# A change to a kernel

A Trainium2 kernel in Tile. Each change is traced through the code before it is run; then its result is given, and at the end why.

## The reference

~~~python
import jax, jax.numpy as jnp
from jax import lax
import numpy as np
D_MODEL = 1024
BATCH = 1
SEQ = 256
DEPTH = 2
CHUNK = 64
N_META = 16
CONV_WIDTH = 31
POOL_WINDOWS = (2, 4, 8, 16)
N_POOL_GROUPS = len(POOL_WINDOWS)
POOL_GROUP = D_MODEL // N_POOL_GROUPS
D_FF = 2816
N_EXPERTS = 8
TOP_K = 2
D_FF_EXPERT = 3584
N_MIX_A = (DEPTH + 1) // 2
N_MIX_B = DEPTH // 2
N_DENSE = (DEPTH + 1) // 2
N_MOE = DEPTH // 2
RMS_EPS = 1e-6
LN_EPS = 1e-5
kernel_name = "hybrid_conv_pool_moe_encoder"
def rms_norm(x, g):
    xf = x.astype(jnp.float32)
    y = xf * lax.rsqrt(jnp.mean(xf * xf, axis=-1, keepdims=True) + RMS_EPS)
    return y.astype(x.dtype) * g
def layer_norm(x, g, b):
    xf = x.astype(jnp.float32)
    mu = jnp.mean(xf, axis=-1, keepdims=True)
    var = jnp.mean(jnp.square(xf - mu), axis=-1, keepdims=True)
    y = (xf - mu) * lax.rsqrt(var + LN_EPS)
    return y.astype(x.dtype) * g + b
def conformer_conv(h, w_pw1, b_pw1, w_dw, b_dw, ln_g, ln_b, w_pw2, b_pw2):
    u = h @ w_pw1 + b_pw1
    a, gate = jnp.split(u, 2, axis=-1)
    u = a * jax.nn.sigmoid(gate)
    u = lax.conv_general_dilated(
        u, w_dw[:, None, :].astype(u.dtype),
        window_strides=(1,), padding=((CONV_WIDTH - 1, 0),),
        dimension_numbers=("NWC", "WIO", "NWC"),
        feature_group_count=D_MODEL) + b_dw
    u = jax.nn.silu(layer_norm(u, ln_g, ln_b))
    return u @ w_pw2 + b_pw2
def multiscale_pool(h, w_group, scale):
    B, L, _ = h.shape
    hg = h.reshape(B, L, N_POOL_GROUPS, POOL_GROUP).astype(jnp.float32)
    pos = jnp.arange(L)
    outs = []
    for gi, w in enumerate(POOL_WINDOWS):
        xg = hg[:, :, gi, :]
        cs = jnp.cumsum(xg, axis=1)
        cs_shift = jnp.pad(cs, ((0, 0), (w, 0), (0, 0)))[:, :L]
        count = jnp.minimum(pos + 1, w).astype(jnp.float32)[None, :, None]
        outs.append((cs - cs_shift) / count - xg)
    pooled = jnp.stack(outs, axis=2).astype(h.dtype)
    mixed = jnp.einsum("blgc,gcd->blgd", pooled, w_group)
    return mixed.reshape(B, L, D_MODEL) * scale
def swiglu(h, w_gate, w_up, w_down):
    return (jax.nn.silu(h @ w_gate) * (h @ w_up)) @ w_down
def moe_swiglu(h, w_router, e_gate, e_up, e_down):
    logits = (h @ w_router).astype(jnp.float32)
    top_vals, top_idx = lax.top_k(logits, TOP_K)
    top_w = jax.nn.softmax(top_vals, axis=-1)
    combine = jnp.sum(jax.nn.one_hot(top_idx, N_EXPERTS, dtype=jnp.float32)
                      * top_w[..., None], axis=-2).astype(h.dtype)
    y = jnp.zeros_like(h)
    for e in range(N_EXPERTS):
        y = y + combine[..., e:e + 1] * swiglu(h, e_gate[e], e_up[e], e_down[e])
    return y
def setup_inputs(seed: int = 0) -> dict:
    key = jax.random.key(seed)
    ks = iter(jax.random.split(key, 32))
    D = D_MODEL
    def nrm(shape, fan_in):
        return jax.random.normal(next(ks), shape, jnp.float32) * (fan_in ** -0.5)
    def gain(shape):
        return 1.0 + 0.05 * jax.random.normal(next(ks), shape, jnp.float32)
    def bias(shape):
        return 0.02 * jax.random.normal(next(ks), shape, jnp.float32)
    return {
        "x": jax.random.normal(next(ks), (BATCH, SEQ, D), jnp.float32),
        "meta_tokens": jax.random.normal(next(ks), (N_META, D), jnp.float32),
        "conv_w_pw1": nrm((N_MIX_A, D, 2 * D), D),
        "conv_b_pw1": bias((N_MIX_A, 2 * D)),
        "conv_w_dw": nrm((N_MIX_A, CONV_WIDTH, D), CONV_WIDTH),
        "conv_b_dw": bias((N_MIX_A, D)),
        "conv_ln_g": gain((N_MIX_A, D)),
        "conv_ln_b": bias((N_MIX_A, D)),
        "conv_w_pw2": nrm((N_MIX_A, D, D), D),
        "conv_b_pw2": bias((N_MIX_A, D)),
        "pool_w_group": nrm((N_MIX_B, N_POOL_GROUPS, POOL_GROUP, POOL_GROUP), POOL_GROUP),
        "pool_scale": gain((N_MIX_B, D)),
        "ffn_w_gate": nrm((N_DENSE, D, D_FF), D),
        "ffn_w_up": nrm((N_DENSE, D, D_FF), D),
        "ffn_w_down": nrm((N_DENSE, D_FF, D), D_FF),
        "moe_w_router": nrm((N_MOE, D, N_EXPERTS), D),
        "moe_w_gate": nrm((N_MOE, N_EXPERTS, D, D_FF_EXPERT), D),
        "moe_w_up": nrm((N_MOE, N_EXPERTS, D, D_FF_EXPERT), D),
        "moe_w_down": nrm((N_MOE, N_EXPERTS, D_FF_EXPERT, D), D_FF_EXPERT),
        "mix_norm_g": gain((DEPTH, D)),
        "ffn_norm_g": gain((DEPTH, D)),
        "final_norm_g": gain((D,)),
    }
def reference(x, meta_tokens,
              conv_w_pw1, conv_b_pw1, conv_w_dw, conv_b_dw, conv_ln_g, conv_ln_b,
              conv_w_pw2, conv_b_pw2,
              pool_w_group, pool_scale,
              ffn_w_gate, ffn_w_up, ffn_w_down,
              moe_w_router, moe_w_gate, moe_w_up, moe_w_down,
              mix_norm_g, ffn_norm_g, final_norm_g):
    B = x.shape[0]
    meta = jnp.broadcast_to(meta_tokens[None].astype(x.dtype), (B, N_META, D_MODEL))
    h = jnp.concatenate([meta, x], axis=1)
    for i in range(DEPTH):
        j = i // 2
        hn = rms_norm(h, mix_norm_g[i])
        if i % 2 == 0:
            h = h + conformer_conv(hn, conv_w_pw1[j], conv_b_pw1[j], conv_w_dw[j],
                                   conv_b_dw[j], conv_ln_g[j], conv_ln_b[j],
                                   conv_w_pw2[j], conv_b_pw2[j])
        else:
            h = h + multiscale_pool(hn, pool_w_group[j], pool_scale[j])
        hn = rms_norm(h, ffn_norm_g[i])
        if i % 2 == 0:
            h = h + swiglu(hn, ffn_w_gate[j], ffn_w_up[j], ffn_w_down[j])
        else:
            h = h + moe_swiglu(hn, moe_w_router[j], moe_w_gate[j], moe_w_up[j], moe_w_down[j])
    h = h[:, N_META:]
    return rms_norm(h, final_norm_g)
_drawn_inputs = setup_inputs
def setup_inputs(seed=0):
    import zlib
    import numpy as np
    out = dict(_drawn_inputs(seed))
    spreads = {}
    factors = {'conv_ln_b': 3.159}
    for name, (base, spread) in spreads.items():
        noise = np.random.default_rng([zlib.crc32(name.encode()), seed]).standard_normal(out[name].shape)
        drawn = base * np.exp(spread * noise) if base else spread * noise
        out[name] = __import__('jax').numpy.asarray(drawn.astype(out[name].dtype))
    for name, factor in factors.items():
        out[name] = (out[name] * factor).astype(out[name].dtype)
    return out
~~~

## The kernel

This version passes the check below. Parts that the changes do not touch are left out, as marked.

~~~python
import numpy as np
import concourse.bass as bass
import concourse.tile as tile
from concourse import mybir
F32 = mybir.dt.float32
F32R = mybir.dt.float32r
I32 = mybir.dt.int32
U32 = mybir.dt.uint32
AF = mybir.ActivationFunctionType
OP = mybir.AluOpType
PSUM = bass.MemoryType.PSUM
D = 1024
SEQ = 256
META = 16
T = SEQ + META
KC = D // 128
TAPS = 31
DFF = 2816
FC = DFF // 128
FH = FC // 2
NE = 8
DFE = 3584
FT = DFE // 512
WINDOWS = (2, 4, 8, 16)
RMS_EPS = 1e-6
LN_EPS = 1e-5
RAW, RAW_BUFS = 2048, 9
UNIT, W_BUFS = 1024, 6
PE_TAPS = ((4, 7), (5, TAPS), (6, TAPS), (7, TAPS))
DG = 8
ABOUT = 5
SECOND_AT = (4, 1)
POOL_AFTER = (2, 4, 6, 7)
COLS = {}
# ... lines 35 to 40 left out
NSMALL = _o
class Weights:
    def __init__(self, nc, raw_pool, hi_pool, lo_pool, tiles):
        self.nc, self.raw_pool, self.hi_pool, self.lo_pool = nc, raw_pool, hi_pool, lo_pool
        self.tiles, self.units = tiles, []
        for i, (_, sizes) in enumerate(tiles):
            s = 0
            for n in sizes:
                self.units.append((i, s, n))
                s += n
        self.raw, self.done, self.ahead = {}, {}, W_BUFS
        self.loaded = self.n_hi = self.n_lo = self.used = self.freed = 0
    def load(self, parts=False):
        if self.loaded == len(self.tiles):
            return
        src, sizes = self.tiles[self.loaded]
        t = self.raw_pool.tile([128, RAW], F32, name="raw")
        s = 0
        for n in sizes if parts else [sum(sizes)]:
            self.nc.sync.dma_start(t[:, s:s + n], src[:, s:s + n])
            s += n
        self.raw[self.loaded] = t
        self.loaded += 1
    def hi(self, upto=None):
        end = min(self.freed + self.ahead, len(self.units))
        while self.n_hi < (end if upto is None else min(end, upto)):
            i, s, n = self.units[self.n_hi]
            hi = self.hi_pool.tile([128, UNIT], F32R, name="w_hi")
            lo = self.lo_pool.tile([128, UNIT], F32R, name="w_lo")
            self.nc.scalar.copy(hi[:, :n], self.raw[i][:, s:s + n])
            self.done[self.n_hi] = (hi[:, :n], lo[:, :n])
            self.n_hi += 1
    def lo(self):
        while self.n_lo < self.n_hi:
            i, s, n = self.units[self.n_lo]
            hi, lo = self.done[self.n_lo]
            self.nc.vector.tensor_sub(lo, self.raw[i][:, s:s + n], hi.bitcast(F32))
            self.n_lo += 1
            if self.n_lo == len(self.units) or self.units[self.n_lo][0] != i:
                del self.raw[i]
                self.load()
    def next(self):
        self.used += 1
        assert self.used <= self.n_lo
        return self.done.pop(self.used - 1)
    def release(self, n=1):
        self.freed += n
        self.hi()
def body(tc, xT, w_pw1, w_pw2, w_gu, w_dn, w_pool, m_gate, m_up, m_down, small, final_g, out):
    from contextlib import ExitStack
    nc = tc.nc
    PE, ACT, DVE, POOL = nc.tensor, nc.scalar, nc.vector, nc.gpsimd
    ctx = ExitStack()
    def pool(stack, name, bufs=1, **kw):
        return stack.enter_context(tc.tile_pool(name=name, bufs=bufs, reuse_waits="tile", **kw))
    ctx.enter_context(tc.manual_schedule())
    consts = pool(ctx, "consts")
# ... lines 98 to 100 left out
    sm = consts.tile([128, NSMALL], F32)
    nc.scalar.dma_start(sm, small)
    def col(name, i):
        return sm[:, COLS[name]][:, i:i + 1]
# ... lines 105 to 108 left out
    tmp = pool(dense, "tmp", 2, side="right")
    h = hp.tile([128, KC, T], F32, name="h")
# ... lines 111 to 125 left out
    def moe_tile(w, i):
        e, f = steps[i]
        for p in range(2):
            tiles.append((w[e, f, p], [1024, 1024]))
# ... lines 130 to 135 left out
    W = Weights(nc, raw_pool, hi_pool, lo_pool, tiles)
    for i in range(RAW_BUFS):
        W.load(parts=i < 2)
    diff = consts.tile([128, SEQ], F32)
    POOL.iota(diff, pattern=[[1, SEQ]], base=0, channel_multiplier=-1,
              allow_small_or_imprecise_dtypes=True)
    diff_m = consts.tile([META, META], F32)
    POOL.iota(diff_m, pattern=[[1, META]], base=META, channel_multiplier=-1,
              allow_small_or_imprecise_dtypes=True)
    slots = consts.tile([128, 128], F32)
    POOL.iota(slots, pattern=[[1, 128]], base=0, channel_multiplier=0,
              allow_small_or_imprecise_dtypes=True)
    mean = consts.tile([128, 128], F32)
    DVE.memset(mean, 1.0 / D)
    avg = consts.tile([128, 128], F32)
    DVE.memset(avg, 1.0 / 128)
    neg_avg = consts.tile([128, 128], F32)
    DVE.memset(neg_avg, -1.0 / 128)
    ones = consts.tile([128, 128], F32)
    DVE.memset(ones, 1.0)
    eps = consts.tile([128, 2], F32)
    DVE.memset(eps[:, 0:1], RMS_EPS)
    DVE.memset(eps[:, 1:2], LN_EPS)
    ident = consts.tile([128, 128], F32)
    DVE.tensor_scalar(ident, diff[:, :128], 0.0, None, op0=OP.is_equal)
    before = consts.tile([128, 128], F32)
    DVE.tensor_scalar(before, diff[:, :128], 0.0, None, op0=OP.is_gt)
    wr = consts.tile([128, KC, NE], F32)
    spare = consts.tile([128, 1], F32)
    def table(func):
        ACT.activation(spare, eps[:, 0:1], func)
    def rsqrt(dst, ms, e, scratch, n, p=128):
        ev = RMS_EPS if e == 0 else LN_EPS
        s = scratch.tile([p, n], F32, name="rs_s", bufs=1)
        ACT.activation(s, ms, AF.Sqrt, bias=eps[:p, e:e + 1])
        r0 = scratch.tile([p, n], F32, name="rs_r", bufs=1)
        DVE.reciprocal(r0, s)
        t1 = scratch.tile([p, n], F32, name="rs_t", bufs=1)
        DVE.scalar_tensor_tensor(t1, r0, -0.5, r0, op0=OP.mult, op1=OP.mult)
        DVE.scalar_tensor_tensor(t1, ms, ev, t1, op0=OP.add, op1=OP.mult)
        DVE.scalar_tensor_tensor(dst, t1, 1.5, r0, op0=OP.add, op1=OP.mult)
    def mm3(ps, w, x, first, last):
        PE.matmul(ps, lhsT=w[0], rhs=x[0], start=first, stop=False)
        PE.matmul(ps, lhsT=w[0], rhs=x[1], start=False, stop=False)
        PE.matmul(ps, lhsT=w[1], rhs=x[0], start=False, stop=last)
    xh = act.tile([128, KC, T], F32R, name="xh")
    xl = act.tile([128, KC, T], F32R, name="xl")
    rstd = act.tile([128, T], F32, name="rstd")
    ssq = act.tile([128, T], F32, name="ssq")
    def split(hi, lo, src):
        ACT.copy(hi, src)
        DVE.tensor_sub(lo, src, hi.bitcast(F32))
    def scaled_hi(k, src, g):
        ACT.activation(xh[:, k], src, AF.Copy, scale=g)
    def scaled_lo(k, src, g):
        DVE.scalar_tensor_tensor(xl[:, k], src, g, xh[:, k].bitcast(F32), op0=OP.mult,
                                 op1=OP.subtract)
    def blocks(w, n):
        return [t.rearrange("p (k m) -> p k m", k=n) for t in w]
    def column(psum, behind, x=(xh, xl)):
        ps = psum.tile([128, T], F32, name="mm")
        wh, wl = blocks(W.next(), KC)
        for k in range(KC):
            mm3(ps, (wh[:, k], wl[:, k]), (x[0][:, k], x[1][:, k]), k == 0, k == KC - 1)
        W.release()
        behind(ps)
        W.lo()
    def square(src, **kw):
        sq = tmp.tile([128, T], F32, name="sq", bufs=3)
        ACT.activation(sq, src, AF.Square, **kw)
        return sq
    def add_square(total, m, src):
        if m == 0:
            ACT.activation(total, src, AF.Square)
        else:
            DVE.tensor_add(total, total, square(src))
    def add_mean(ps, n, x):
        PE.matmul(ps, lhsT=mean, rhs=x, start=(n == 0), stop=(n == KC - 1))
    with ExitStack() as cs:
# ... lines 215 to 217 left out
        psum = pool(cs, "cps", 5, space=PSUM)
        pstat = pool(cs, "cst", 1, space=PSUM)
        u = cv.tile([128, KC, TAPS - 1 + T], F32, name="u")
        v = cv.tile([128, KC, T], F32, name="v")
# ... lines 222 to 229 left out
        ms = pstat.tile([128, T], F32, name="ms")
# ... lines 231 to 253 left out
        def build_diags():
            if not pe_taps:
                return
            group = pe_taps.pop(0)
            t = dg_pool.tile([128, DG, 128], F32, name="dg")
            for i, (c, j) in enumerate(group):
                ACT.activation(t[:, i], ident, AF.Copy, scale=col("w_dw", c * TAPS + j))
            diags.append((group, t))
        sig = {}
        def glu_gate(c, ps):
            if c == 0:
                W.lo()
                for k in range(KC):
                    add_mean(ms, k, v[:, k])
                rsqrt(rstd, ms, 0, tmp, T)
            a = tmp.tile([128, T], F32, name="hn")
            DVE.tensor_mul(a, ps, rstd)
            sig[c] = tmp.tile([128, T], F32, name="sig")
            ACT.activation(sig[c], a, AF.Sigmoid, bias=col("b_pw1", KC + c))
        def glu(c, ps):
            b = tmp.tile([128, T], F32, name="hn")
            DVE.tensor_mul(b, ps, rstd)
            DVE.scalar_tensor_tensor(u[:, c, TAPS - 1:], b, col("b_pw1", c), sig.pop(c), op0=OP.add,
                                     op1=OP.mult)
# ... lines 278 to 287 left out
        mu = pstat.tile([128, T], F32, name="mu")
        msq = pstat.tile([128, T], F32, name="ms")
        z0 = cv.tile([128, T], F32, name="z0")
        z = lambda c: z0 if c == ABOUT else v[:, c]
        cm, n_sum, shifted = [], [0], []
        def shift():
            while cm and done:
                c = done.pop(0)
                DVE.tensor_sub(z(c), v[:, c], cm[0])
                shifted.append((c, square(z(c))))
        def sums():
            while shifted:
                c, sq = shifted.pop(0)
                add_mean(msq, n_sum[0], sq)
                add_mean(mu, n_sum[0], z(c))
                n_sum[0] += 1
        pc = {}
        while diags:
            group, t = diags.pop(0)
            for i, (c, j) in enumerate(group):
                if j == 0:
                    pc[c] = psum.tile([128, T], F32, name="mm")
# ... lines 310 to 323 left out
            if ABOUT in done and not cm:
                cm.append(pstat.tile([128, T], F32, name="cm"))
# ... lines 326 to 337 left out
        sh = sx.tile([128, KC, T], F32R, name="sh")
        slo = sx.tile([128, KC, T], F32R, name="slo")
        d2 = tmp.tile([128, T], F32, name="hn")
        ACT.activation(d2, mu, AF.Square)
        var = tmp.tile([128, T], F32, name="sig")
# ... lines 343 to 345 left out
        dr = cv.tile([128, T], F32, name="dr")
        DVE.tensor_mul(dr, mu, rstd)
        s = None
        for k in range(KC + 1):
            prev = s
            if k < KC:
                n = tmp.tile([128, T], F32, name="hn")
                DVE.tensor_mul(n, z(k), rstd)
                DVE.tensor_sub(n, n, dr)
                s = tmp.tile([128, T], F32, name="sig")
# ... lines 356 to 358 left out
        def mixed(m, ps):
            DVE.scalar_tensor_tensor(h[:, m], ps, col("b_pw2", m), h[:, m], op0=OP.add, op1=OP.add)
            scaled_hi(m, h[:, m], col("ffn_g0", m))
            scaled_lo(m, h[:, m], col("ffn_g0", m))
            add_square(ssq, m, h[:, m])
        ws = [blocks(W.next(), KC) for _ in range(4)]
        ps4 = [psum.tile([128, T], F32, name="mm") for _ in range(4)]
# ... lines 366 to 378 left out
    h3 = h[:, :, META:]
    toks = ((0, META, 128), (1, META + 128, 128), (2, 0, META))
    po = pool(dense, "po", side="right")
    y_t = po.tile([128, 2, D], F32, name="y_t")
    y_m = po.tile([META, D], F32, name="y_m")
    band = po.tile([128, 4, SEQ], F32R, name="band")
    band_m = po.tile([META, 4, META], F32R, name="band_m")
    def make_band(dst, diff, n, scratch):
        c0 = scratch.tile([n[0], n[1]], F32, name="b0", bufs=1)
        eq = scratch.tile([n[0], n[1]], F32, name="b1", bufs=1)
        DVE.tensor_scalar(eq, diff, 0.0, None, op0=OP.is_equal)
        for i, w in enumerate(WINDOWS):
            DVE.tensor_scalar(c0, diff, 0.0, 1.0 / w, op0=OP.is_ge, op1=OP.mult)
            DVE.scalar_tensor_tensor(c0, diff, float(w), c0, op0=OP.is_lt, op1=OP.mult)
            DVE.tensor_sub(dst[:, i], c0, eq)
    with ExitStack() as cs:
        ff = pool(cs, "ff", side="right")
        psum = pool(cs, "fps", 3, space=PSUM)
        pstat = pool(cs, "fst", 1, space=PSUM)
        ppool = pool(cs, "fpt", 2, space=PSUM)
        gh = ff.tile([128, FH, T], F32R, name="gh")
        gl = ff.tile([128, FH, T], F32R, name="gl")
        ms = pstat.tile([128, T], F32, name="ms")
        sl = {}
        def gate(s, f, ps):
            if s == 0 and f == 0:
                PE.matmul(ms, lhsT=mean, rhs=ssq, start=True, stop=True)
                rsqrt(rstd, ms, 0, tmp, T)
            a = tmp.tile([128, T], F32, name="hn")
            DVE.tensor_mul(a, ps, rstd)
            sl[f] = tmp.tile([128, T], F32, name="sig")
            ACT.activation(sl[f], a, AF.Silu)
        def up(f, ps):
            b = tmp.tile([128, T], F32, name="hn")
            DVE.tensor_mul(b, ps, rstd)
            DVE.tensor_mul(b, b, sl.pop(f))
            split(gh[:, f], gl[:, f], b)
        st = pstat.tile([128, 3], F32, name="st")
        def pool_sums():
            for b, t0, n in toks:
                PE.matmul(st[:n, b:b + 1], lhsT=ssq[:, t0:t0 + n], rhs=mean[:, 0:1], start=True,
                          stop=True)
        def pool_products(g):
            wh, wl = blocks(W.next(), 2)
            pt = ppool.tile([128, 2, 256], F32, name="pt")
            pm = ppool.tile([META, 256], F32, name="pm", bufs=1)
            for b, t0, n in toks:
                ps = pm if b == 2 else pt[:, b]
                for c in range(2):
                    k = 2 * g + c
                    x = (xh[:, k, t0:t0 + n], xl[:, k, t0:t0 + n])
                    mm3(ps, x, (wh[:, c], wl[:, c]), c == 0, c == 1)
            W.release()
            d = slice(g * 256, g * 256 + 256)
            ACT.copy(y_t[:, :, d], pt)
            ACT.copy(y_m[:, d], pm)
            W.lo()
        for s in range(2):
# ... lines 437 to 447 left out
            for m in range(KC):
                ps = psum.tile([128, T], F32, name="mm")
                for k0, n in ((0, 6), (6, 5)):
                    wh, wl = blocks(W.next(), n)
                    for k in range(n):
                        mm3(ps, (wh[:, k], wl[:, k]), (gh[:, k0 + k], gl[:, k0 + k]),
                            k0 + k == 0, k0 + k == FH - 1)
                    W.release()
                    if k0 == 0:
                        W.lo()
                DVE.tensor_add(h[:, m], ps, h[:, m])
                if s == 1:
                    g = col("mix_g1", m)
                    scaled_hi(m, h[:, m], g)
                    scaled_lo(m, h[:, m], g)
                    add_square(ssq, m, h[:, m])
                W.lo()
                if s == 1 and m in POOL_AFTER[:-1]:
                    pool_products(POOL_AFTER.index(m))
        pool_products(3)
        pool_sums()
        rst = po.tile([128, 3], F32, name="rst")
        for p, c in ((128, slice(0, 2)), (META, slice(2, 3))):
            rsqrt(rst[:p, c], st[:p, c], 0, ff, c.stop - c.start, p)
    res = pool(ctx, "res")
    xth = res.tile([128, 2, D], F32R, name="xth")
    xtl = res.tile([128, 2, D], F32R, name="xtl")
    rc = res.tile([128, 2, NE, 2], F32, name="rc")
    posm = res.tile([128, 2, NE], F32, name="posm")
    cnt_i = res.tile([128, 1], I32, name="cnt_i")
    rt = pool(ctx, "rt")
    with ExitStack() as cs:
        yp = pool(cs, "yp", side="right")
        psum = pool(cs, "pps", 2, space=PSUM)
        ptr = pool(cs, "ptr", 4, space=PSUM)
        pacc = pool(cs, "pacc", 1, space=PSUM)
        yh, yl = (t.rearrange("p k t -> p (k t)")[:, :2 * D].rearrange("p (b d) -> p b d", b=2)
                  for t in (xh, xl))
        ymh = yp.tile([META, D], F32R, name="ymh")
        yml = yp.tile([META, D], F32R, name="yml")
        lgT = pacc.tile([NE, SEQ], F32, name="lgT")
        tr = {}
        def weigh(d):
            d = slice(d * 512, d * 512 + 512)
            for hi, lo, src, r in ((yh[:, 0, d], yl[:, 0, d], y_t[:, 0, d], rst[:, 0:1]),
                                   (yh[:, 1, d], yl[:, 1, d], y_t[:, 1, d], rst[:, 1:2]),
                                   (ymh[:, d], yml[:, d], y_m[:, d], rst[:META, 2:3])):
                ACT.activation(hi, src, AF.Copy, scale=r)
                DVE.scalar_tensor_tensor(lo, src, r, hi.bitcast(F32), op0=OP.mult, op1=OP.subtract)
        def window(m):
            d = slice(m * 128, m * 128 + 128)
            g = m // 2
            ps = psum.tile([128, SEQ], F32, name="po")
            PE.matmul(ps, lhsT=yh[:, 0, d], rhs=band[:, g], start=True, stop=False)
            PE.matmul(ps, lhsT=yl[:, 0, d], rhs=band[:, g], start=False, stop=False)
            PE.matmul(ps[:, 128:], lhsT=yh[:, 1, d], rhs=band[:, g, :128], start=False, stop=False)
            PE.matmul(ps[:, 128:], lhsT=yl[:, 1, d], rhs=band[:, g, :128], start=False, stop=False)
            PE.matmul(ps[:, :META], lhsT=ymh[:, d], rhs=band_m[:, g], start=False, stop=False)
            PE.matmul(ps[:, :META], lhsT=yml[:, d], rhs=band_m[:, g], start=False, stop=True)
            DVE.scalar_tensor_tensor(h3[:, m], ps, col("pool_scale", m), h3[:, m],
                                     op0=OP.mult, op1=OP.add)
        def to_tokens(m):
            PE.matmul(lgT, lhsT=wr[:, m], rhs=h3[:, m], start=(m == 0), stop=(m == KC - 1))
            for t in range(2):
                if m % 4 == 0:
                    tr[t] = ptr.tile([128, 512], F32, name="tr")
                PE.transpose(tr[t][:, m % 4 * 128:(m % 4 + 1) * 128],
                             h3[:, m, t * 128:(t + 1) * 128], ident)
        def token_split(half):
            s = slice(half * 512, half * 512 + 512)
            for t in range(2):
                split(xth[:, t, s], xtl[:, t, s], tr[t])
        def token_squares(half):
            for t in range(2):
                ACT.activation(tr[t], tr[t], AF.Square, accum_out=sq4[:, half, t:t + 1])
        sq4 = rt.tile([128, 2, 2], F32, name="sq4")
        weigh(0)
        for m in range(KC + 1):
            if m == 2:
                weigh(1)
            if m < KC:
                window(m)
            if m:
                to_tokens(m - 1)
            if m == 4:
                token_split(0)
                token_squares(0)
        lgs = rt.tile([NE, SEQ], F32, name="lgs")
        DVE.tensor_copy(lgs, lgT)
        pl = psum.tile([128, 2, NE], F32, name="po")
        for t in range(2):
            PE.transpose(pl[:, t], lgs[:, t * 128:(t + 1) * 128], ident[:NE, :NE])
        lg = rt.tile([128, 2, NE], F32, name="lg")
        DVE.tensor_copy(lg, pl)
        m8 = rt.tile([128, 2, 8], F32, name="m8")
        ix = rt.tile([128, 2, 8], U32, name="ix")
        ixf = rt.tile([128, 2, 8], F32, name="ixf")
        for t in range(2):
            DVE.max(m8[:, t], lg[:, t])
            DVE.max_index(ix[:, t], m8[:, t], lg[:, t])
        DVE.tensor_copy(ixf, ix)
        oh = rt.tile([128, 2, 2, NE], F32, name="oh")
        sel = rt.tile([128, 2, NE], F32, name="sel")
        for t in range(2):
            for r in range(2):
                DVE.tensor_scalar(oh[:, t, r], slots[:, :NE], ixf[:, t, r:r + 1], None,
                                  op0=OP.is_equal)
        DVE.tensor_add(sel, oh[:, :, 0], oh[:, :, 1])
        pp = psum.tile([128, 3, NE], F32, name="po")
        PE.matmul(pp[:, 0], lhsT=before, rhs=sel[:, 0], start=True, stop=True)
        PE.matmul(pp[:, 1], lhsT=before, rhs=sel[:, 1], start=True, stop=False)
        PE.matmul(pp[:, 1], lhsT=ones, rhs=sel[:, 0], start=False, stop=True)
        PE.matmul(pp[:, 2], lhsT=ones, rhs=sel[:, 0], start=True, stop=False)
        PE.matmul(pp[:, 2], lhsT=ones, rhs=sel[:, 1], start=False, stop=True)
        token_split(1)
        DVE.scalar_tensor_tensor(posm, pp[:, 0:2], 1.0, sel, op0=OP.add, op1=OP.mult)
        DVE.tensor_scalar(posm, posm, -1.0, None, op0=OP.add)
        token_squares(1)
        mst = rt.tile([128, 2], F32, name="mst")
        mxc = rt.tile([128, 1], F32, name="mxc")
        DVE.reduce_max(mxc, pp[:, 2], axis=mybir.AxisListType.X)
        DVE.tensor_copy(cnt_i, mxc)
    def factors_of_tokens():
        DVE.tensor_add(mst, sq4[:, 0], sq4[:, 1])
        DVE.tensor_scalar(mst, mst, 1.0 / D, None, op0=OP.mult)
        rst = rt.tile([128, 2], F32, name="rst3")
        rsqrt(rst, mst, 0, rt, 2)
        dl = rt.tile([128, 2], F32, name="dl")
        DVE.tensor_sub(dl, m8[:, :, 1], m8[:, :, 0])
        DVE.tensor_mul(dl, dl, rst)
        ex = rt.tile([128, 2], F32, name="ex")
        ACT.activation(ex, dl, AF.Exp)
        den = rt.tile([128, 2], F32, name="den")
        DVE.tensor_scalar(den, ex, 1.0, None, op0=OP.add)
        wt = rt.tile([128, 2, 2], F32, name="wt")
        DVE.reciprocal(wt[:, :, 0], den)
        DVE.tensor_mul(wt[:, :, 1], wt[:, :, 0], ex)
        for t in range(2):
            DVE.tensor_scalar(rc[:, t, :, 0], oh[:, t, 0], wt[:, t, 0:1], None, op0=OP.mult)
            DVE.scalar_tensor_tensor(rc[:, t, :, 0], oh[:, t, 1], wt[:, t, 1:2], rc[:, t, :, 0],
                                     op0=OP.mult, op1=OP.add)
            DVE.tensor_copy(rc[:, t, :, 1], rst[:, t:t + 1].to_broadcast([128, NE]))
        table(AF.Silu)
# ... lines 591 to 593 left out
    yacc = acc.tile([128, 2, D], F32, name="yacc")
    grow = acc.tile([128, D], F32, name="grow")
    nc.scalar.dma_start(grow, bass.AP(tensor=final_g.tensor, offset=final_g.offset,
                                      ap=[[0, 128], [1, D]]))
    def assign(P, e, base):
        for t in range(2):
            if base:
                DVE.tensor_scalar(P[:, t], slots, float(base), posm[:, t, e:e + 1], op0=OP.add,
                                  op1=OP.is_equal)
            else:
                DVE.tensor_scalar(P[:, t], slots, posm[:, t, e:e + 1], None, op0=OP.is_equal)
    def gather(e, pm, tiles, base):
        P, xgh, xgl, PT, cr = tiles
        def features(kk):
            ps = pm.tile([128, 512], F32, name="m")
# ... lines 609 to 622 left out
        def factors():
            ps = pm.tile([128, 512], F32, name="m")
            for t in range(2):
                PE.transpose(ps[:, t * 128:(t + 1) * 128], P[:, t].bitcast(F32), ident)
            for t in range(2):
                PE.matmul(ps[:, 256:258], lhsT=P[:, t].bitcast(F32), rhs=rc[:, t, e],
                          start=(t == 0), stop=(t == 1))
            ACT.copy(PT, ps[:, :256])
            DVE.tensor_copy(cr, ps[:, 256:258])
        return ([lambda: assign(P, e, base)]
                + [lambda kk=kk: features(kk) for kk in range(0, KC, 2)] + [factors])
    def scatter(py, PT, cr, pm, ws):
        yh = ws.tile([128, D], F32R, name="yh", bufs=1)
        yl = ws.tile([128, D], F32R, name="yl", bufs=1)
        def weigh(s):
            ACT.activation(yh[:, s], py[:, s], AF.Copy, scale=cr[:, 0:1])
            DVE.scalar_tensor_tensor(yl[:, s], py[:, s], cr[:, 0:1], yh[:, s].bitcast(F32),
                                     op0=OP.mult, op1=OP.subtract)
        def add(t, s):
            ps = pm.tile([128, 512], F32, name="m")
            PE.matmul(ps, lhsT=PT[:, t * 128:(t + 1) * 128], rhs=yh[:, s], start=True, stop=False)
            PE.matmul(ps, lhsT=PT[:, t * 128:(t + 1) * 128], rhs=yl[:, s], start=False, stop=True)
            DVE.tensor_add(yacc[:, t, s], ps, yacc[:, t, s])
        ss = [slice(0, 512), slice(512, 1024)]
        return ([lambda s=s: weigh(s) for s in ss] + [lambda: None]
                + [lambda t=t, s=s: add(t, s) for t in range(2) for s in ss])
    with ExitStack() as cs:
# ... lines 650 to 653 left out
        pm = pool(cs, "mpm", 2, space=PSUM)
        experts, side = {}, []
        def beside():
            W.release()
            if side:
                side.pop(0)()
            W.lo()
        def expert_tiles():
            return (ws.tile([128, 2, 128], F32R, name="P"),
                    ws.tile([128, KC, 128], F32R, name="xgh"),
                    ws.tile([128, KC, 128], F32R, name="xgl"),
                    ws.tile([128, 256], F32R, name="PT"), ws.tile([128, 2], F32, name="cr"))
        def flip_tiles():
            return (ws.tile([128, 512], F32R, name="hh"), ws.tile([128, 512], F32R, name="hl"))
        spares = {}
        def start_expert(e):
            tiles = spares.pop("expert", None) or expert_tiles()
            experts[e] = tiles[1:]
            return gather(e, pm, tiles, 0)
        def project(ps, e, mid=None):
            xgh, xgl = experts[e][:2]
            for k in range(KC):
                if k % 2 == 0:
                    wh, wl = blocks(W.next(), 2)
                if k == 4 and mid:
                    mid()
                PE.matmul(ps, lhsT=xgh[:, k], rhs=wh[:, k % 2], start=(k == 0), stop=False)
                PE.matmul(ps, lhsT=xgl[:, k], rhs=wh[:, k % 2], start=False, stop=False)
                PE.matmul(ps, lhsT=xgh[:, k], rhs=wl[:, k % 2], start=False, stop=(k == KC - 1))
                if k % 2 and k < KC - 1:
                    beside()
        def flip(h_t, tiles=None):
            ps = pm.tile([128, 512], F32, name="m")
            for j in range(4):
                PE.transpose(ps[:, j * 128:(j + 1) * 128], h_t[:, j * 128:(j + 1) * 128], ident)
            hh, hl = tiles or flip_tiles()
            split(hh, hl, ps)
            return hh, hl
        def down(py, hh, hl, f, half_done=None):
            for i in range(8):
                s, j = divmod(i, 4)
# ... lines 695 to 706 left out
        def second_groups():
# ... lines 708 to 712 left out
            sl = ws.tile([128, 512], F32, name="sl")
            with tc.If(count > 128), ExitStack() as cs:
                wp = pool(cs, "ow", 1)
                ht = wp.tile([128, 512], F32, name="ht", bufs=1)
                def products(ps, xs, src, first=True, last=True):
                    w = wp.tile([128, 512], F32, name="w", bufs=2)
                    nc.sync.dma_start(w, src)
                    for i, x in enumerate(xs):
                        PE.matmul(ps, lhsT=x.bitcast(F32), rhs=w, start=first and i == 0,
                                  stop=last and i == len(xs) - 1)
                for e in range(NE):
                    for piece in gather(e, pm, tiles, 128):
                        piece()
                    py = py_pool.tile([128, D], F32, name="py")
                    for f in range(FT):
                        pg = pg_pool.tile([128, 512], F32, name="pg")
                        pu = pu_pool.tile([128, 512], F32, name="pu")
# ... lines 730 to 745 left out
        pieces = start_expert(0)
        for piece in pieces[:-1]:
            piece()
        factors_of_tokens()
        pieces[-1]()
# ... lines 751 to 755 left out
        for e, f in steps:
            if (e, f) == steps[-1]:
                W.ahead = 3
            pg = pg_pool.tile([128, 512], F32, name="pg")
# ... lines 760 to 762 left out
            sl = ws.tile([128, 512], F32, name="sl")
# ... lines 764 to 766 left out
            pu = pu_pool.tile([128, 512], F32, name="pu")
            project(pu, e)
            ht = ws.tile([128, 512], F32, name="ht")
# ... lines 770 to 774 left out
            if prev:
# ... lines 776 to 780 left out
                if pf == 0:
                    py = py_pool.tile([128, D], F32, name="py")
# ... lines 783 to 789 left out
        pieces = scatter(py, *experts.pop(NE - 1)[2:], pm, ws)
        sq = ws.tile([128, 2, 2], F32, name="sq", bufs=1)
        r = ws.tile([128, 2], F32, name="r", bufs=1)
        o = [ws.tile([128, D], F32, name="o", tag="xgh") for _ in range(2)]
        def half_done(s):
            pieces[s]()
            c = slice(s * 512, s * 512 + 512)
            for t in range(2):
                pieces[3 + 2 * t + s]()
                ACT.activation(o[t][:, c], yacc[:, t, c], AF.Square, accum_out=sq[:, s, t:t + 1])
# ... lines 800 to 832 left out
    wr = i["moe_w_router"][0].reshape(KC, 128, NE).transpose(1, 0, 2).reshape(128, KC * NE)
    parts = {"b_pw1": chunks(i["conv_b_pw1"][0]), "w_dw": dw, "b_dw": chunks(i["conv_b_dw"][0]),
             "ln_g": chunks(i["conv_ln_g"][0]), "ln_b": chunks(i["conv_ln_b"][0]),
             "b_pw2": chunks(i["conv_b_pw2"][0]), "mix_g0": chunks(i["mix_norm_g"][0]),
             "mix_g1": chunks(i["mix_norm_g"][1]), "ffn_g0": chunks(i["ffn_norm_g"][0]),
             "ffn_g1": chunks(i["ffn_norm_g"][1]), "pool_scale": chunks(i["pool_scale"][0]),
             "w_router": wr}
# ... lines 840 to 842 left out
def kernel(**inputs):
    import concourse.bacc as bacc
    from concourse.bass_utils import run_bass_kernel_spmd
    nc = bacc.Bacc("TRN2", target_bir_lowering=False, num_devices=1)
    arrays = layout({n: np.asarray(v) for n, v in inputs.items()})
    aps = {n: nc.dram_tensor(n, a.shape, mybir.dt.from_np(a.dtype), kind="ExternalInput").ap()
           for n, a in arrays.items()}
    out = nc.dram_tensor("out_0", (SEQ, D), F32, kind="ExternalOutput").ap()
    with tile.TileContext(nc) as tc:
        body(tc, out=out, **aps)
    r = run_bass_kernel_spmd(nc, [arrays], core_ids=[0])
    return r.results[0]["out_0"].reshape(1, SEQ, D)
~~~

## The check

Each version is built for the chip and then run in the instruction-level simulator with its race detector on. The run must end, and the outputs must be finite and agree with the reference within bounds. A version can fail by a data race, a semaphore race, a deadlock, NaN or inf, wrong values, a read of memory that it has not written, or a refusal by the build. The simulator fills memory that was never written with NaN and refuses most reads of bytes that still belong to an earlier tile. Tile gives a tile its slot at its first write; tiles of one tag take their slots in the order in which the code first writes them, while other ready work may be reordered; a deadlock over slots is found when the kernel is built.

## Change 1, to the kernel above

~~~diff
--- before.py
+++ after.py
@@ -4,6 +4,7 @@
 from concourse import mybir
 F32 = mybir.dt.float32
 F32R = mybir.dt.float32r
+BF16 = mybir.dt.bfloat16
 I32 = mybir.dt.int32
 U32 = mybir.dt.uint32
 AF = mybir.ActivationFunctionType
@@ -143,7 +144,7 @@
     POOL.iota(diff_m, pattern=[[1, META]], base=META, channel_multiplier=-1,
               allow_small_or_imprecise_dtypes=True)
     slots = consts.tile([128, 128], F32)
-    POOL.iota(slots, pattern=[[1, 128]], base=0, channel_multiplier=0,
+    POOL.iota(slots, pattern=[[1, 128]], base=1, channel_multiplier=0,
               allow_small_or_imprecise_dtypes=True)
     mean = consts.tile([128, 128], F32)
     DVE.memset(mean, 1.0 / D)
@@ -151,15 +152,15 @@
     DVE.memset(avg, 1.0 / 128)
     neg_avg = consts.tile([128, 128], F32)
     DVE.memset(neg_avg, -1.0 / 128)
-    ones = consts.tile([128, 128], F32)
+    ones = consts.tile([128, 128], BF16)
     DVE.memset(ones, 1.0)
     eps = consts.tile([128, 2], F32)
     DVE.memset(eps[:, 0:1], RMS_EPS)
     DVE.memset(eps[:, 1:2], LN_EPS)
     ident = consts.tile([128, 128], F32)
     DVE.tensor_scalar(ident, diff[:, :128], 0.0, None, op0=OP.is_equal)
-    before = consts.tile([128, 128], F32)
-    DVE.tensor_scalar(before, diff[:, :128], 0.0, None, op0=OP.is_gt)
+    upto = consts.tile([128, 128], BF16)
+    DVE.tensor_scalar(upto, diff[:, :128], 0.0, None, op0=OP.is_ge)
     wr = consts.tile([128, KC, NE], F32)
     spare = consts.tile([128, 1], F32)
     def table(func):
@@ -415,24 +416,21 @@
             split(gh[:, f], gl[:, f], b)
         st = pstat.tile([128, 3], F32, name="st")
         def pool_sums():
-            for b, t0, n in toks:
-                PE.matmul(st[:n, b:b + 1], lhsT=ssq[:, t0:t0 + n], rhs=mean[:, 0:1], start=True,
+            for b, t0, _ in toks:
+                PE.matmul(st[:, b:b + 1], lhsT=ssq[:, t0:t0 + 128], rhs=mean[:, 0:1], start=True,
                           stop=True)
-        def pool_products(g):
+        def pool_products(g, between=None):
             wh, wl = blocks(W.next(), 2)
-            pt = ppool.tile([128, 2, 256], F32, name="pt")
-            pm = ppool.tile([META, 256], F32, name="pm", bufs=1)
-            for b, t0, n in toks:
-                ps = pm if b == 2 else pt[:, b]
-                for c in range(2):
-                    k = 2 * g + c
+            ps = [ppool.tile([128, 256], F32, name="pt") for _ in range(2)]
+            ps.append(ppool.tile([META, 256], F32, name="pm", bufs=1))
+            for c in range(2):
+                k = 2 * g + c
+                for b, t0, n in toks:
                     x = (xh[:, k, t0:t0 + n], xl[:, k, t0:t0 + n])
-                    mm3(ps, x, (wh[:, c], wl[:, c]), c == 0, c == 1)
-            W.release()
-            d = slice(g * 256, g * 256 + 256)
-            ACT.copy(y_t[:, :, d], pt)
-            ACT.copy(y_m[:, d], pm)
-            W.lo()
+                    mm3(ps[b], x, (wh[:, c], wl[:, c]), c == 0, c == 1)
+                if c == 0 and between:
+                    between()
+            return ps
         for s in range(2):
             for f in range(FH):
                 column(psum, lambda ps: gate(s, f, ps))
@@ -452,23 +450,47 @@
                     for k in range(n):
                         mm3(ps, (wh[:, k], wl[:, k]), (gh[:, k0 + k], gl[:, k0 + k]),
                             k0 + k == 0, k0 + k == FH - 1)
+                    if k0 == 0:
+                        W.release()
+                        W.lo()
+                last = s == 1 and m == KC - 1
+                if not last:
                     W.release()
-                    if k0 == 0:
-                        W.lo()
                 DVE.tensor_add(h[:, m], ps, h[:, m])
                 if s == 1:
                     g = col("mix_g1", m)
+                    if last:
+                        sq = square(h[:, m])
+                        DVE.tensor_add(ssq, ssq, sq)
                     scaled_hi(m, h[:, m], g)
                     scaled_lo(m, h[:, m], g)
-                    add_square(ssq, m, h[:, m])
-                W.lo()
+                    if not last:
+                        add_square(ssq, m, h[:, m])
+                if not last:
+                    W.lo()
                 if s == 1 and m in POOL_AFTER[:-1]:
-                    pool_products(POOL_AFTER.index(m))
-        pool_products(3)
-        pool_sums()
+                    i = POOL_AFTER.index(m)
+                    y = pool_products(i)
+                    for b, t in enumerate((y_t[:, 0], y_t[:, 1], y_m)):
+                        ACT.copy(t[:, i * 256:i * 256 + 256], y[b])
+                    W.release()
+                    W.lo()
+        y = pool_products(3, pool_sums)
         rst = po.tile([128, 3], F32, name="rst")
-        for p, c in ((128, slice(0, 2)), (META, slice(2, 3))):
-            rsqrt(rst[:p, c], st[:p, c], 0, ff, c.stop - c.start, p)
+        rsqrt(rst, st, 0, ff, 3)
+        yh, yl = (t.rearrange("p k t -> p (k t)")[:, :2 * D].rearrange("p (b d) -> p b d", b=2)
+                  for t in (xh, xl))
+        ym = {}
+        def weigh(g, src, pool, **kw):
+            d = slice(g * 256, g * 256 + 256)
+            ym[g] = [pool.tile([META, 256], F32R, name="ym", **kw) for _ in range(2)]
+            for b, hi, lo in ((0, yh[:, 0, d], yl[:, 0, d]), (1, yh[:, 1, d], yl[:, 1, d]),
+                              (2, *ym[g])):
+                r = rst[:META if b == 2 else 128, b:b + 1]
+                ACT.activation(hi, src[b], AF.Copy, scale=r)
+                DVE.scalar_tensor_tensor(lo, src[b], r, hi.bitcast(F32), op0=OP.mult,
+                                         op1=OP.subtract)
+        weigh(3, y, tmp, tag="hn")
     res = pool(ctx, "res")
     xth = res.tile([128, 2, D], F32R, name="xth")
     xtl = res.tile([128, 2, D], F32R, name="xtl")
@@ -479,104 +501,120 @@
     with ExitStack() as cs:
         yp = pool(cs, "yp", side="right")
         psum = pool(cs, "pps", 2, space=PSUM)
-        ptr = pool(cs, "ptr", 4, space=PSUM)
-        pacc = pool(cs, "pacc", 1, space=PSUM)
-        yh, yl = (t.rearrange("p k t -> p (k t)")[:, :2 * D].rearrange("p (b d) -> p b d", b=2)
-                  for t in (xh, xl))
-        ymh = yp.tile([META, D], F32R, name="ymh")
-        yml = yp.tile([META, D], F32R, name="yml")
-        lgT = pacc.tile([NE, SEQ], F32, name="lgT")
+        ptr = pool(cs, "ptr", 2, space=PSUM)
+        iw = yp.tile([128, KC, 128 + NE], F32, name="iw")
+        for k in range(KC):
+            POOL.tensor_copy(iw[:, k, :128], ident)
+        POOL.tensor_copy(iw[:, :, 128:], wr)
+        lg = rt.tile([128, 2, NE], F32, name="lg")
         tr = {}
-        def weigh(d):
-            d = slice(d * 512, d * 512 + 512)
-            for hi, lo, src, r in ((yh[:, 0, d], yl[:, 0, d], y_t[:, 0, d], rst[:, 0:1]),
-                                   (yh[:, 1, d], yl[:, 1, d], y_t[:, 1, d], rst[:, 1:2]),
-                                   (ymh[:, d], yml[:, d], y_m[:, d], rst[:META, 2:3])):
-                ACT.activation(hi, src, AF.Copy, scale=r)
-                DVE.scalar_tensor_tensor(lo, src, r, hi.bitcast(F32), op0=OP.mult, op1=OP.subtract)
         def window(m):
             d = slice(m * 128, m * 128 + 128)
             g = m // 2
+            o = slice(m % 2 * 128, m % 2 * 128 + 128)
             ps = psum.tile([128, SEQ], F32, name="po")
             PE.matmul(ps, lhsT=yh[:, 0, d], rhs=band[:, g], start=True, stop=False)
             PE.matmul(ps, lhsT=yl[:, 0, d], rhs=band[:, g], start=False, stop=False)
             PE.matmul(ps[:, 128:], lhsT=yh[:, 1, d], rhs=band[:, g, :128], start=False, stop=False)
             PE.matmul(ps[:, 128:], lhsT=yl[:, 1, d], rhs=band[:, g, :128], start=False, stop=False)
-            PE.matmul(ps[:, :META], lhsT=ymh[:, d], rhs=band_m[:, g], start=False, stop=False)
-            PE.matmul(ps[:, :META], lhsT=yml[:, d], rhs=band_m[:, g], start=False, stop=True)
+            PE.matmul(ps[:, :META], lhsT=ym[g][0][:, o], rhs=band_m[:, g], start=False, stop=False)
+            PE.matmul(ps[:, :META], lhsT=ym[g][1][:, o], rhs=band_m[:, g], start=False, stop=True)
             DVE.scalar_tensor_tensor(h3[:, m], ps, col("pool_scale", m), h3[:, m],
                                      op0=OP.mult, op1=OP.add)
+        parts = ((6, 7), (0, 1, 2), (3, 4, 5))
         def to_tokens(m):
-            PE.matmul(lgT, lhsT=wr[:, m], rhs=h3[:, m], start=(m == 0), stop=(m == KC - 1))
+            i = [m in p for p in parts].index(True)
+            j = parts[i].index(m)
             for t in range(2):
-                if m % 4 == 0:
-                    tr[t] = ptr.tile([128, 512], F32, name="tr")
-                PE.transpose(tr[t][:, m % 4 * 128:(m % 4 + 1) * 128],
-                             h3[:, m, t * 128:(t + 1) * 128], ident)
-        def token_split(half):
-            s = slice(half * 512, half * 512 + 512)
+                if j == 0:
+                    tr[i, t] = ptr.tile([128, 3, 128 + NE], F32, name="tr%d" % i, bufs=2)
+                PE.matmul(tr[i, t][:, j], lhsT=h3[:, m, t * 128:(t + 1) * 128], rhs=iw[:, m],
+                          start=True, stop=True)
             for t in range(2):
-                split(xth[:, t, s], xtl[:, t, s], tr[t])
-        def token_squares(half):
+                p = tr[i, t][:, j, 128:]
+                if m == parts[0][0]:
+                    DVE.tensor_copy(lg[:, t], p)
+                else:
+                    DVE.tensor_add(lg[:, t], p, lg[:, t])
+        def feature_part(i, t):
+            p = parts[i]
+            tok = lambda x: x[:, t, p[0] * 128:(p[-1] + 1) * 128].rearrange("p (k d) -> p k d", d=128)
+            return tr[i, t][:, :len(p), :128], tok(xth), tok(xtl)
+        def token_hi(i):
             for t in range(2):
-                ACT.activation(tr[t], tr[t], AF.Square, accum_out=sq4[:, half, t:t + 1])
-        sq4 = rt.tile([128, 2, 2], F32, name="sq4")
-        weigh(0)
-        for m in range(KC + 1):
-            if m == 2:
-                weigh(1)
-            if m < KC:
-                window(m)
-            if m:
-                to_tokens(m - 1)
-            if m == 4:
-                token_split(0)
+                src, hi, _ = feature_part(i, t)
+                ACT.copy(hi, src)
+        def token_lo(i):
+            for t in range(2):
+                src, hi, lo = feature_part(i, t)
+                DVE.tensor_sub(lo, src, hi.bitcast(F32))
+        def token_squares(i):
+            for t in range(2):
+                src = feature_part(i, t)[0]
+                ACT.activation(src, src, AF.Square, accum_out=sq6[:, i, t:t + 1])
+        sq6 = rt.tile([128, 3, 2], F32, name="sq6")
+        weigh(0, (y_t[:, 0, 0:256], y_t[:, 1, 0:256], y_m[:, 0:256]), yp, bufs=6)
+        order = [m for p in parts for m in p]
+        for i in range(KC + 1):
+            if i < KC:
+                window(order[i])
+            if i in (0, 2):
+                d = slice((i // 2 + 1) * 256, (i // 2 + 2) * 256)
+                weigh(i // 2 + 1, (y_t[:, 0, d], y_t[:, 1, d], y_m[:, d]), yp, bufs=6)
+            if i:
+                to_tokens(order[i - 1])
+            if i == 3:
+                token_hi(0)
+                token_lo(0)
                 token_squares(0)
-        lgs = rt.tile([NE, SEQ], F32, name="lgs")
-        DVE.tensor_copy(lgs, lgT)
-        pl = psum.tile([128, 2, NE], F32, name="po")
-        for t in range(2):
-            PE.transpose(pl[:, t], lgs[:, t * 128:(t + 1) * 128], ident[:NE, :NE])
-        lg = rt.tile([128, 2, NE], F32, name="lg")
-        DVE.tensor_copy(lg, pl)
+            if i == 6:
+                token_hi(1)
+                token_lo(1)
+                token_squares(1)
+            if i in (4, 7):
+                W.release(1 if i == 4 else 1)
+                W.lo()
+        token_hi(2)
         m8 = rt.tile([128, 2, 8], F32, name="m8")
         ix = rt.tile([128, 2, 8], U32, name="ix")
-        ixf = rt.tile([128, 2, 8], F32, name="ixf")
         for t in range(2):
             DVE.max(m8[:, t], lg[:, t])
+        for t in range(2):
             DVE.max_index(ix[:, t], m8[:, t], lg[:, t])
-        DVE.tensor_copy(ixf, ix)
         oh = rt.tile([128, 2, 2, NE], F32, name="oh")
-        sel = rt.tile([128, 2, NE], F32, name="sel")
-        for t in range(2):
-            for r in range(2):
-                DVE.tensor_scalar(oh[:, t, r], slots[:, :NE], ixf[:, t, r:r + 1], None,
-                                  op0=OP.is_equal)
+        sel = rt.tile([128, 2, NE], BF16, name="sel")
+        ids = rt.tile([128, 2, 2], F32, name="ids")
+        DVE.tensor_scalar(ids, ix[:, :, 0:2], 1.0, None, op0=OP.add)
+        DVE.tensor_tensor(oh, slots[:, None, None, :NE].to_broadcast([128, 2, 2, NE]),
+                          ids[:, :, :, None].to_broadcast([128, 2, 2, NE]), op=OP.is_equal)
         DVE.tensor_add(sel, oh[:, :, 0], oh[:, :, 1])
         pp = psum.tile([128, 3, NE], F32, name="po")
-        PE.matmul(pp[:, 0], lhsT=before, rhs=sel[:, 0], start=True, stop=True)
-        PE.matmul(pp[:, 1], lhsT=before, rhs=sel[:, 1], start=True, stop=False)
-        PE.matmul(pp[:, 1], lhsT=ones, rhs=sel[:, 0], start=False, stop=True)
-        PE.matmul(pp[:, 2], lhsT=ones, rhs=sel[:, 0], start=True, stop=False)
-        PE.matmul(pp[:, 2], lhsT=ones, rhs=sel[:, 1], start=False, stop=True)
-        token_split(1)
-        DVE.scalar_tensor_tensor(posm, pp[:, 0:2], 1.0, sel, op0=OP.add, op1=OP.mult)
-        DVE.tensor_scalar(posm, posm, -1.0, None, op0=OP.add)
-        token_squares(1)
+        PE.matmul(pp[:, 1], lhsT=ones, rhs=sel[:, 0], start=True, stop=False)
+        PE.matmul(pp[:, 1], lhsT=upto, rhs=sel[:, 1], start=False, stop=True)
+        PE.matmul(pp[:, 0], lhsT=upto, rhs=sel[:, 0], start=True, stop=True)
+        DVE.tensor_mul(posm, pp[:, 0:2], sel)
+        token_squares(2)
+        pc = psum.tile([128, NE], F32, name="po")
+        for t in range(2):
+            PE.matmul(pc, lhsT=ones, rhs=sel[:, t], start=(t == 0), stop=(t == 1))
+        def after_assign():
+            token_lo(2)
+            mxc = rt.tile([128, 1], F32, name="mxc")
+            DVE.reduce_max(mxc, pc, axis=mybir.AxisListType.X)
+            DVE.tensor_copy(cnt_i, mxc)
+    ex = rt.tile([128, 2], F32, name="ex")
+    rst = rt.tile([128, 2], F32, name="rst3")
+    def factors_of_tokens():
         mst = rt.tile([128, 2], F32, name="mst")
-        mxc = rt.tile([128, 1], F32, name="mxc")
-        DVE.reduce_max(mxc, pp[:, 2], axis=mybir.AxisListType.X)
-        DVE.tensor_copy(cnt_i, mxc)
-    def factors_of_tokens():
-        DVE.tensor_add(mst, sq4[:, 0], sq4[:, 1])
+        DVE.tensor_add(mst, sq6[:, 0], sq6[:, 1])
+        DVE.tensor_add(mst, mst, sq6[:, 2])
         DVE.tensor_scalar(mst, mst, 1.0 / D, None, op0=OP.mult)
-        rst = rt.tile([128, 2], F32, name="rst3")
         rsqrt(rst, mst, 0, rt, 2)
         dl = rt.tile([128, 2], F32, name="dl")
         DVE.tensor_sub(dl, m8[:, :, 1], m8[:, :, 0])
         DVE.tensor_mul(dl, dl, rst)
-        ex = rt.tile([128, 2], F32, name="ex")
         ACT.activation(ex, dl, AF.Exp)
+    def weights_of_tokens():
         den = rt.tile([128, 2], F32, name="den")
         DVE.tensor_scalar(den, ex, 1.0, None, op0=OP.add)
         wt = rt.tile([128, 2, 2], F32, name="wt")
@@ -744,10 +782,14 @@
                     for piece in scatter(py, PT, cr, pm, ws):
                         piece()
         pieces = start_expert(0)
-        for piece in pieces[:-1]:
+        pieces[0]()
+        after_assign()
+        for i, piece in enumerate(pieces[1:-1]):
             piece()
-        factors_of_tokens()
-        pieces[-1]()
+            if i == 0:
+                factors_of_tokens()
+        weights_of_tokens()
+        side.append(pieces[-1])
         for t in range(2):
             side.append(lambda t=t: DVE.tensor_add(yacc[:, t], xth[:, t].bitcast(F32),
                                                    xtl[:, t].bitcast(F32)))
~~~

### Trace

1. The hunks, in order.
 - `BF16` is added.
 - `slots` has base 1; `ones` and the new `upto` (`is_ge`) are bf16; `before` goes.
 - `pool_sums` uses 128 tokens for all three columns of `st`.
 - `pool_products` takes two `pt` tiles and one `pm`, loops c outside b, and returns PSUM.
 - In the down loop the last unit's release moves away, and the last square moves ahead.
 - `rsqrt` runs once over `rst` [128,3]; `weigh(3)` reads PSUM and puts `ym` on tag `hn` of `tmp`.
 - The token section gets `iw`, tags `tr0`..`tr2`, `sq6`, split `token_hi`/`token_lo`, a new order, two releases, bf16 routing and `pc`.
 - `after_assign` runs after the pools close; the token factors are split into two functions, and the first `factors` piece moves to `side`.

2. Routing constants. `upto[p,j]` is 1 for j >= p, so `pp[:,0]` is an inclusive count: 1 for the first selected token. `posm` is count times `sel`, which is 0 when unselected. `slots` is 1..128, so count 1 meets slot 0 and 0 meets none. For base 128 the targets are 129..256. `ids` is the index plus 1 against 1..8. Both operands of these matmuls are bf16, with values 0 and 1, summed in fp32 PSUM: exact. The group on `pp[:,1]` finishes before the start on `pp[:,0]` clears the bank's bits. The numbering closes.

3. `pool_sums`. Slices are 16:144, 144:272 and 0:128 of T = 272, so all 384 entries of `st` are written before `rsqrt(rst, st, 0, ff, 3)`. Each start clears bits but not data, as the Trainium skill's PSUM page says, so earlier columns stay. The last `add_square` became `square` plus `DVE.tensor_add(ssq, ssq, sq)`, which is written before the sums.

4. PSUM banks in the dense part: `mm` 3, `ms` and `st` 2, `pt` 2, `pm` 1, giving 8. With c outside, three accumulation groups are open at once, but each sits in its own tile and bank. For groups 0 to 2 the copies read the tiles before the next group takes the two `pt` slots. Legal.

5. Weight counters. At m = 7, s = 1, the k0 = 0 release and `W.lo()` leave `n_lo` up to freed + 6. The last down unit and pool unit 3 then bring `used` to freed + 2, so the assertion holds. Both are released at i = 4 and i = 7, one each, and both were read by earlier matmuls. The total matches the two removed releases.

6. Does `weigh(3)` overwrite something still needed? Its `yh` columns are 768..1023 and 1792..2047 in the flat view. Rows k = 6 and 7 of `xh` begin at 1632 and 1904, so they overlap, but the matmuls reading them are issued earlier, and Tile's write-after-read dependency keeps the ACT write behind them. The `lo` read `src[b]` comes from unmodified PSUM. The `ym` pair takes both `hn` slots: 256 columns in a 272-column slot. No printed use of `hn` follows before window 7. The name `rst` is rebound in `body`, but only after all four `weigh` calls, so the closure sees the right tile each time.

7. Token loop. Order is 6,7,0,1,2,3,4,5.
 - i = 0: window(6) uses `ym[3]`; then `weigh(1)`.
 - i = 2: window(0) uses `ym[0]`, written by `weigh(0)`; then `weigh(2)`.
 - i = 4: window(2) uses `ym[1]`.
 - i = 6: window(4) uses `ym[2]`.
 - i = 8: only `to_tokens(5)`.

 Six `ym` tiles in `yp` match `bufs=6`. PSUM is `po` 2 plus three tags of 2, giving 8; each `tr` tile is 3*136*4 = 1632 bytes, inside one 2 KiB bank. `iw` is filled by POOL from SBUF only. Output columns 0..127 are the transposed features and 128..135 the logits; m = 6 copies into `lg` and the rest add. These close.

8. Split and squares per part. For part 0 at i = 3 the order is `token_hi(0)`, `token_lo(0)`, `token_squares(0)`. Part 1 at i = 6 keeps it. `token_squares` is `ACT.activation(src, src, AF.Square, accum_out=...)`: its output is the PSUM source itself, so after it the bank holds x*x. Does part 2 keep the order?
 - After the loop: `token_hi(2)`, so `xth` columns 384..767 get the rounded x.
 - After `DVE.tensor_mul(posm, ...)`: `token_squares(2)`, so `tr[2,0]` and `tr[2,1]` now hold x*x in all 384 feature columns.
 - `token_lo(2)` stands only in `after_assign`, called after `pieces[0]()`. It computes `DVE.tensor_sub(lo, src, hi.bitcast(F32))` with src now x*x.

 Tile's dependencies preserve this program order: the read follows the write to the same bytes. So `xtl` there is x*x - hi(x), and `xth + xtl` is x*x rather than x.

9. Effect. The printed `DVE.tensor_add(yacc[:, t], xth[:, t]..., xtl[:, t]...)` makes the residual x*x on 384 of 1024 features for all 256 tokens. For x = -1.5, hi is about -1.5, lo is 3.75 and the sum is 2.25. Everything is finite. `features` is partly left out, so whether expert inputs use `xtl` too is not needed: the residual alone is wrong. The squares in `sq6` and the logits in `lg` are taken from intact data.

10. Closed pools. `after_assign` reads `tr[2,t]` and `pc` after `pps` and `ptr` are left. Of the pieces only `assign`, on SBUF, is called between in the printed lines, and no new PSUM tile is printed as written before these reads. Whether the builder objects to a tile of a closed pool is not shown and stays a lesser possibility.

11. Later pieces. `factors` on `side` is queued before the `yacc` additions, and `weights_of_tokens` has filled `rc` by then. `ex` and `rst` are written in `factors_of_tokens` before they are read. The broadcast operands of `oh` have three free dimensions, [2,2,8]. SBUF in `yp` goes from 8192 to 4352 + 6144 = 10496 bytes, a small growth.

12. Weighing. The fault in step 8 occurs on every schedule and gives finite, grossly different outputs. The closed-pool reads are the only printed place that might stop it sooner, and nothing shown makes them fail. The forecast is wrong values.

Verdict before the run: it gives wrong values (chance of passing: 4 in 100).

### Result

The version gave wrong values.

~~~text
output 0 (1, 256, 1024): relative error 1.195e+00 (under 2e-2 is asked for); farthest at (0, 155, 749): 12.295614242553711 for -4.424304962158203
~~~

## Trying a fix

Step 8 found this fault. Feature 749 of `output 0` lies in 384..767, the columns of part 2, whose low half is taken from squared PSUM; 12.29 for -4.42 and relative error 1.195 fit that. `token_lo(2)` must precede `token_squares(2)`; parts 0 and 1 already have that order.

~~~diff
--- before.py
+++ after.py
@@ -594,4 +594,5 @@
         PE.matmul(pp[:, 0], lhsT=upto, rhs=sel[:, 0], start=True, stop=True)
         DVE.tensor_mul(posm, pp[:, 0:2], sel)
+        token_lo(2)
         token_squares(2)
         pc = psum.tile([128, NE], F32, name="po")
@@ -599,5 +600,4 @@
             PE.matmul(pc, lhsT=ones, rhs=sel[:, t], start=(t == 0), stop=(t == 1))
         def after_assign():
-            token_lo(2)
             mxc = rt.tile([128, 1], F32, name="mxc")
             DVE.reduce_max(mxc, pc, axis=mybir.AxisListType.X)
~~~

The subtraction now reads the intact transposed features, after `token_hi(2)` and before the in-place square, so `xth + xtl` is x again. It also stands before `ptr` closes, which leaves only `pc` read later, as in the version that ran. No tile or space is added, and no wait can close a cycle. What remains is a second fault in values, in the routing or the left-out lines, that the gross error hid; the arithmetic of the printed parts closes. Chance of passing: 90 in 100.

The patched version passed the check.

The run confirms that part 2's low half has to be taken before the in-place square; the patched version was not run on a chip. The patch cures the fault. It gives up the delay of `token_lo(2)` until after the first `assign`, a part of the change. Both hunks are one move and were tested together. "12.29" should read 12.30, since 12.2956 rounds up.

## Why change 1 failed

The deciding rule comes from the code: every read of the original value must precede the in-place square. Tile keeps the traced order of a write and a later read, so no race is reported and the subtraction is computed on the overwritten value. In the kernel before the change, `token_split(1)` wrote both halves before `token_squares(1)`, which protected them. A chip following the same dependencies would also compute x*x; not run.

The trace in hindsight. The forecast of wrong values was right, and by the real cause: steps 8 and 9, which decide it, hold. The runs settle the doubt of step 10. The failing version read `tr[2, t]` and `pc` in `after_assign`, after the `with` block had closed, and still ran to its end; the patched version reads `pc` there and passes the check. Step 9 left the expert inputs open because `features` is partly left out, and did not rest on them.

To carry over. When a split into high and low parts is pulled apart in time, list every operation on the source between the two halves, and check whether one, such as a square taken for its `accum_out`, overwrites the source in place.
